# A change to a kernel

A Trainium2 kernel in raw Bass. Each change is traced through the code before it is run; then its result is given, and at the end why.

## The inputs

From the reference program:

~~~python
D_MODEL = 1024
BATCH = 1
SEQ = 512
DEPTH = 2
DEC_BATCH = 8
DEC_SEQ = 8
PAST_LEN = 4096
PAGE_SIZE = 128
D_MIX = D_MODEL
LRU_WIDTH = D_MIX // 4
LRU_BLOCKS = 4
LRU_BLOCK_W = LRU_WIDTH // LRU_BLOCKS
LRU_CONV_W = 4
LRU_C = 8.0
SC_WIDTH = D_MIX // 4
SC_CONV_W = 3
MLA_HEADS = 8
QK_NOPE = 64
QK_ROPE = 32
V_HEAD = (D_MIX - LRU_WIDTH - SC_WIDTH) // MLA_HEADS
Q_LORA = 256
KV_LORA = 128
ROPE_THETA = 10000.0
Q_BLOCK = 128
SM_SCALE = (QK_NOPE + QK_ROPE) ** -0.5
N_IN = 2 * LRU_WIDTH + 3 * SC_WIDTH + Q_LORA + KV_LORA + QK_ROPE
N_GROUPS = 4
EXPERTS_PER_GROUP = 4
N_EXPERTS = N_GROUPS * EXPERTS_PER_GROUP
TOP_K = 2
D_FF_EXPERT = D_MODEL // 4
ALPHA = (2 * DEPTH) ** 0.25
BETA = (8 * DEPTH) ** -0.25
LN_EPS = 1e-5
RMS_EPS = 1e-6
kernel_name = "hymba_rglru_sconv_mla_hmoe_step"
~~~

The reference program's inputs, by name, type and shape:

~~~text
x_prompt: float32 [1, 512, 1024]
x_sample: float32 [8, 8, 1024]
cache_ckv: float32 [2, 320, 128, 128]
cache_krope: float32 [2, 320, 128, 32]
state_lru_h: float32 [2, 8, 256]
state_lru_conv: float32 [2, 8, 3, 256]
state_sconv: float32 [2, 8, 2, 256]
page_table: int32 [8, 32]
w_in: float32 [2, 1024, 1696]
lru_conv_w: float32 [2, 4, 256]
lru_conv_b: float32 [2, 256]
lru_gate_x_w: float32 [2, 4, 64, 64]
lru_gate_x_b: float32 [2, 256]
lru_gate_a_w: float32 [2, 4, 64, 64]
lru_gate_a_b: float32 [2, 256]
lru_lambda: float32 [2, 256]
sc_conv_w: float32 [2, 3, 256]
q_norm_g: float32 [2, 256]
kv_norm_g: float32 [2, 128]
w_uq: float32 [2, 256, 768]
w_uk: float32 [2, 128, 8, 64]
w_uv: float32 [2, 128, 8, 64]
w_out: float32 [2, 1024, 1024]
ln_mix_g: float32 [2, 1024]
ln_mix_b: float32 [2, 1024]
router_group_w: float32 [2, 1024, 4]
router_group_b: float32 [2, 4]
router_expert_w: float32 [2, 1024, 16]
router_expert_b: float32 [2, 16]
w_gate: float32 [2, 16, 1024, 256]
w_up: float32 [2, 16, 1024, 256]
w_down: float32 [2, 16, 256, 1024]
ln_ffn_g: float32 [2, 1024]
ln_ffn_b: float32 [2, 1024]
~~~

## The kernel

This version passes the check below. Parts that the changes do not touch are left out, as marked.

~~~python
from contextlib import ExitStack
import numpy as np
import concourse.bass as bass
from concourse import mybir
F32 = mybir.dt.float32
I32 = mybir.dt.int32
ALU = mybir.AluOpType
ACT = mybir.ActivationFunctionType
AX = mybir.AxisListType.X
P = 128
D = 1024
DEPTH = 2
SEQ = 512
NB = 8
NS = 8
NTOK = SEQ + NB * NS
TILES = 5
KC = D // P
W = 256
NH, NOPE, ROPE, VH = 8, 64, 32, 64
QK = NOPE + ROPE
QL, R = 256, 128
PAST, PAGE = 4096, 128
KEYS_ROW = 8
ROWS_PAGE = PAGE // KEYS_ROW
PAGES_CH = P // ROWS_PAGE
CHUNKS = PAST // PAGE // PAGES_CH
NE, FF = 16, 256
C = 128
SCALE = QK ** -0.5
# ... lines 31 to 33 left out
OVER = 2 * NTOK // (C + 1)
SLOTS = (NE + OVER) * C
# ... lines 36 to 50 left out
def cols(t):
    return slice(P * t, P * t + rows(t))
# ... lines 53 to 56 left out
class Own:
    def __init__(self, eng, sem, base=0):
        self.eng, self.sem, self.base, self.n = eng, sem, base, 0
    def __call__(self, ins):
        self.n += 1
        ins.then_inc(self.sem, 1)
    def settle(self):
        self.eng.wait_ge(self.sem, self.base + self.n)
    def link(self, ins):
        self(ins)
        self.settle()
def build(nc, a, o):
    ctx = ExitStack()
    with ctx:
# ... lines 71 to 73 left out
        for name in ["x_loaded", "table_loaded", "const_loaded", "xs_zeroed", "arena_clear", "zero_ready",
                     "idx_base", "layer_end", "layer_go"]:
            lasting[name] = ctx.enter_context(nc.semaphore(name))
        x_loaded, table_loaded, const_loaded = (lasting[n] for n in ["x_loaded", "table_loaded", "const_loaded"])
        xs_zeroed, arena_clear, zero_ready = (lasting[n] for n in ["xs_zeroed", "arena_clear", "zero_ready"])
        idx_base, layer_end, layer_go = (lasting[n] for n in ["idx_base", "layer_end", "layer_go"])
        ring_loaded = [ctx.enter_context(nc.semaphore(f"ring_loaded{i}")) for i in range(RING)]
        kv_loaded = [ctx.enter_context(nc.semaphore(f"kv_loaded{i}")) for i in range(2 * CHUNKS)]
# ... lines 82 to 84 left out
        def sem(name):
            s = ctx.enter_context(nc.semaphore(name))
# ... lines 87 to 93 stand in the diff
        xt_made, xt_act, xt_dve = sem("xt_made"), sem("xt_act"), sem("xt_dve")
        fm_made, fm_act, fm_dve = sem("fm_made"), sem("fm_act"), sem("fm_dve")
# ... lines 96 to 106 left out
        s_made, s_taken, nm_ready, p_ready = sem("s_made"), sem("s_taken"), sem("nm_ready"), sem("p_ready")
        pt_made, pt_taken, pv_made, o_ready, ot_made, ot_taken = (
            sem("pt_made"), sem("pt_taken"), sem("pv_made"), sem("o_ready"), sem("ot_made"), sem("ot_taken"))
# ... lines 110 to 112 left out
        lat_made, lat_act, lat_dve = sem("lat_made"), sem("lat_act"), sem("lat_dve")
        sc_made, sc_taken = sem("sc_made"), sem("sc_taken")
# ... lines 115 to 120 stand in the diff
        rt_made, lg_ready, re_ready, le_ready, ree_ready = (
            sem("rt_made"), sem("lg_ready"), sem("re_ready"), sem("le_ready"), sem("ree_ready"))
# ... lines 123 to 135 left out
        X = sb("X", [P, TILES, D])
        xt_mem = sb("xt_mem", [P, KC * NTOK])
        ring = sb("ring", [P, RING, SLAB])
        catT = sb("catT", [P, KC, NTOK])
        CKV = sb("CKV", [P, TILES, R])
# ... lines 141 to 152 left out
        zero = sb("zero", [P, 256])
        arena = sb("arena", [P, 17800])
        small = sb("small", [P, 64])
        idx_f = sb("idx_f", [P, NB * CHUNKS])
        idx_i = sb("idx_i", [P, NB * CHUNKS], I32)
        idx_1 = sb("idx_1", [P, 2 * CHUNKS], I32)
        w12 = sb("w12", [P, 2, TILES])
        slot_i = sb("slot_i", [P, 2, TILES], I32)
        over_i = sb("over_i", [1, 1 + OVER], I32)
        PS = ctx.enter_context(nc.psum_tensor("PS", [P, 8, 512], F32))
        xT = xt_mem[:, :].rearrange("p (c t) -> p c t", c=KC)
# ... lines 164 to 169 stand in the diff
        ident = const[:, C_ID:C_ID + P]
        tri = const[:, C_TRI:C_TRI + P]
        ones = const[:, C_ONE:C_ONE + P]
        mask = const[:, C_MASK:C_MASK + SEQ]
        mask_new = const[0:NB * NS, C_NEW:C_NEW + NB * NH * NS]
# ... lines 175 to 182 left out
        table = arena[:, 512:768].bitcast(I32)
        at = [0]
        def take(n):
            at[0] += n
            assert at[0] <= 17800, at[0]
            return arena[:, at[0] - n:at[0]]
        def v3(ap, k):
            return ap.rearrange("p (a b) -> p a b", a=k)
        PT = v3(take(TILES * 416), TILES)
        cqT = v3(take(2 * NTOK), 2)
        Q = v3(take(2 * 768), 2)
        at[0] = 0
        KT = v3(take(NH * SEQ)[0:QK, :], NH)
        V = v3(take(4 * NH * VH), 4)
        lru_at = at[0]
        xa_pad, z_pad, XC, SI, SR, A, U = (v3(take(2 * LP), 2) for _ in range(7))
        ZC = U
        rope_tmp = v3(take(4 * 640), 4)
        junk = take(QL)
# ... lines 202 to 208 stand in the diff
        ropT = take(2 * 2 * P).rearrange("p (b k n) -> p b k n", b=2, k=2)
        QLb = take(NB * NH * NS).rearrange("p (b h s) -> p b h s", b=NB, h=NH)
# ... lines 211 to 217 stand in the diff
        XE = v3(take(2 * D), 2)
        XET = take(2 * D).rearrange("p (b k n) -> p b k n", b=2, k=KC)
        SG = v3(take(2 * 2 * C), 2)
        HT = take(2 * 2 * C).rearrange("p (b k n) -> p b k n", b=2, k=2)
        YE = v3(take(2 * D), 2)
        G = take(4 * D).rearrange("p (b k n) -> p b k n", b=2, k=2)
# ... lines 224 to 231 stand in the diff
        eps = sb("eps", [P, 2])
        HS = sb("HS", [P, 2, NB])
        xs = nc.dram_tensor("xs", (SLOTS, D), F32, kind="Internal").ap()
        ys = nc.dram_tensor("ys", (SLOTS, D), F32, kind="Internal").ap()
# ... lines 236 to 255 left out
        def _(sp):
            sp.dma_start(const[:, :], a["const"]).then_inc(const_loaded, 16)
            sp.dma_start(X[:, 0:4, :], a["x_prompt"].rearrange("a (t p) d -> p (a t) d", p=P)).then_inc(x_loaded, 16)
            sp.dma_start(X[0:64, 4, :], a["x_sample"].rearrange("b s d -> (b s) d")).then_inc(x_loaded, 16)
            def w_in_load(l, n):
# ... lines 261 to 271 stand in the diff
                def expert_load(e, slot, k):
                    src = lay(a[["w_gate", "w_up", "w_down"][k]], l)[bass.ds(e, 1)]
                    if k < 2:
                        src = src.rearrange("e (p c) f -> (e p) (c f)", c=KC)
# ... lines 276 to 285 left out
                    w_out_load(n)
# ... lines 287 to 292 stand in the diff
                sp.dma_start(lay(o["ckv_s"], l).rearrange("b s r -> (b s) r"), CKV[0:64, 4, :]).then_inc(out_stored, 16)
                sp.dma_start(lay(o["kr_s"], l).rearrange("b s r -> (b s) r"), KR[0:64, 4, :]).then_inc(out_stored, 16)
                sp.wait_ge(kn_made, NH)
                sp.dma_start(ln_rows, lay(a["ln_mix"], l).partition_broadcast(P)).then_inc(ln_loaded, 16)
# ... lines 297 to 304 left out
                sp.sem_inc(states_stored, 1)
# ... lines 306 to 310 left out
                sp.dma_start(ln_rows, lay(a["ln_ffn"], l).partition_broadcast(P)).then_inc(ln_loaded, 16)
# ... lines 312 to 314 left out
                def ye_store(e, q):
                    sp.wait_ge(ye_act, e + 1)
                    sp.wait_ge(ye_dve, e + 1)
                    sp.sem_inc(sp_held, 1)
                    sp.dma_start(ys.rearrange("(e s) d -> e s d", s=C)[bass.ds(e, 1)].rearrange("e s d -> (e s) d"),
                                 YE[:, q, :]).then_inc(ye_stored[q], 16)
                def moe_step(e, q, load_x=True, load_gu=True, load_dn=True):
                    if load_x:
                        sp.wait_ge(xet_made, 2 * e + 2)
                        sp.sem_inc(sp_held, 1)
                        xe_load(e + 2, q)
                    if load_gu:
                        sp.wait_ge(gu_made, e + 1)
                        sp.sem_inc(sp_held, 1)
# ... lines 329 to 350 left out
                for q in range(2):
                    sp.wait_ge(ye_stored[q], 16 * NE // 2)
                n_over = sp.value_load(over_i[0:1, 0:1], min_val=0, max_val=OVER)
                with sp.If(n_over > 0):
                    with sp.Fori(0, n_over) as i:
# ... lines 356 to 365 left out
                        sp.sem_inc(sp_held, 1)
# ... lines 367 to 369 left out
                        sp.sem_inc(sp_held, 1)
                sp.sem_inc(ov_done, 1)
# ... lines 372 to 375 left out
                sp.sem_inc(layer_end, 1)
                sp.wait_ge(layer_go, l + 1)
                sp.sem_inc(sp_held, 1)
            sp.dma_start(o["y_p"].rearrange("a (t p) d -> p (a t) d", p=P), X[:, 0:4, :]).then_inc(x_loaded, 16)
            sp.dma_start(o["y_s"].rearrange("b s d -> (b s) d"), X[0:64, 4, :]).then_inc(x_loaded, 16)
# ... lines 381 to 390 stand in the diff
                pool.wait_ge(states_stored, 1)
                pool.memset(QRB, 0.0).then_inc(qrb_zero, 1)
                def gather(b, q, g):
                    s = CHUNKS * q + g
                    pool.tensor_copy(idx_1[:, s:s + 1], idx_i[:, bass.ds(b * CHUNKS + g, 1)]).then_inc(slot_idx, 1)
                    pool.wait_ge(slot_idx, b * CHUNKS + g + 1)
                    pool.sem_inc(pool_held, 1)
# ... lines 398 to 404 left out
                with pool.Fori(0, NB // 2 - 1) as i:
                    for q in range(2):
                        for g in range(CHUNKS):
                            pool.wait_ge(pvl_made, (2 * i + q) * CHUNKS + g + 1)
# ... lines 409 to 414 left out
                pool.wait_ge(xs_zeroed, 32)
# ... lines 416 to 434 left out
                pool.sem_inc(pool_held, 1)
                pool.drain()
                pool.sem_clear(layer_range)
                pool.sem_inc(layer_go, 1)
        @block.scalar
        def _(act):
            act.wait_ge(const_loaded, 16)
            with act.Fori(0, DEPTH) as l:
# ... lines 443 to 445 left out
                act.dma_start(kvg[:, :], lay(a["kvg"], l).partition_broadcast(P)).then_inc(kvg_loaded, 16)
# ... lines 447 to 451 left out
                act.dma_start(rbias[:, :], lay(a["rbias"], l).partition_broadcast(P)).then_inc(rout_loaded, 16)
# ... lines 453 to 458 left out
                for m in range(2, 8):
                    act.wait_ge(fm_made, m + 1)
                    j = m % 2
                    if m < 6:
                        f = ACT.Gelu_apprx_tanh if m < 4 else ACT.Copy
# ... lines 464 to 471 stand in the diff
                    act.wait_ge(tm_made, t + 1)
                    act.activation(PT[0:rows(t), t, :], PS[0:rows(t), 4 + t % 4, 0:416], ACT.Copy).then_inc(tm_taken, 1)
                act.wait_ge(par_loaded, 16)
                for g in range(2):
                    for j in range(2):
                        n = 2 * g + j
                        act.wait_ge(gate_made, n + 1)
                        dst, bias = (SI, SR)[g], par[:, j, P_GXB + g:P_GXB + g + 1]
                        act.activation(dst[:, j, 0:512], PS[:, n % 2, :], ACT.Sigmoid, bias=bias)
                        act.activation(dst[:, j, 512:600], PS[:, 2 + n % 2, 0:88], ACT.Sigmoid, bias=bias).then_inc(gate_taken, 1)
                act.wait_ge(ssq_ready, 1)
                act.activation(RST, SSQ, ACT.Sqrt, bias=eps[:, 0:1]).then_inc(rms_ready, 1)
                for t in range(TILES):
                    act.wait_ge(kt_made, t + 1)
                    for k in range(2):
                        ins = act.activation(cqT[:, k, cols(t)], PS[:, t % 2, P * k:P * k + rows(t)], ACT.Identity,
                                             scale=par[:, k, P_QG:P_QG + 1])
# ... lines 489 to 491 left out
                act.activation(lam_t[:, 0:2], lam_t[:, 0:2], ACT.Ln, bias=1.0).then_inc(lam_ln, 1)
                def qt_copy(t):
# ... lines 494 to 496 left out
                    act.activation(dst, src, ACT.Copy).then_inc(qt_act, 1)
# ... lines 498 to 507 left out
                for h in range(NH):
                    act.wait_ge(kn_made, h + 1)
                    act.activation(KT[0:NOPE, h, :], PS[0:NOPE, h % 2, :], ACT.Copy).then_inc(kn_taken, 1)
                act.wait_ge(loga_ready, 1)
                act.activation(A[:, :, 0:600], SR[:, :, 0:600], ACT.Exp)
                act.activation(U[:, :, 0:600], SR[:, :, 0:600], ACT.Tanh, scale=-1.0).then_inc(expa_ready, 1)
                act.wait_ge(mult2_ready, 1)
                act.activation(U[:, :, 0:600], SR[:, :, 0:600], ACT.Sqrt).then_inc(mult_ready, 1)
                act.wait_ge(st_made, 1)
# ... lines 517 to 530 stand in the diff
                ot_copy(3)
# ... lines 532 to 567 stand in the diff
                    for t in range(TILES):
                        r = rows(t)
                        act.wait_ge(var_ready, n * TILES + t + 1)
                        act.activation(BN[0:r, t % 2, 14:15], BN[0:r, t % 2, 13:14], ACT.Sqrt, bias=eps[0:r, 1:2]
# ... lines 572 to 575 left out
                act.activation(rt[:, 100:120], rt[:, 100:120], ACT.Exp).then_inc(re_ready, 1)
                act.wait_ge(le_ready, 1)
                act.activation(rt[:, 240:260], rt[:, 240:260], ACT.Exp).then_inc(ree_ready, 1)
                act.wait_ge(scattered, l * (16 * 2 * TILES) + 16 * 2 * TILES)
                act.activation(X[:, 0:4, :], X[:, 0:4, :], ACT.Copy, scale=ALPHA)
                act.activation(X[0:64, 4, :], X[0:64, 4, :], ACT.Copy, scale=ALPHA).then_inc(ax_ready, 1)
                def xet_copy(e, q):
                    act.wait_ge(xet_made, 2 * e + 1)
                    act.activation(XET[:, q, 0:4, :], v3(PS[:, 0, :], 4), ACT.Copy).then_inc(xet_act, 1)
                def silu(e, q):
                    act.wait_ge(gu_made, e + 1)
                    act.activation(SG[:, q, :], PS[:, 2 + q, 0:2 * C], ACT.Silu).then_inc(silu_ready, 1)
                def ye_copy(e, q, wait_store):
# ... lines 589 to 591 left out
                    act.activation(YE[:, q, 0:512], PS[:, 4 + 2 * q, :], ACT.Copy).then_inc(ye_act, 1)
# ... lines 593 to 610 left out
                with act.If(n_over > 0):
                    with act.Fori(0, n_over) as i:
                        act.wait_ge(ov_pe, 3 * i + 1)
                        act.activation(XET[:, 0, 0:4, :], v3(PS[:, 0, :], 4), ACT.Copy).then_inc(ov_act, 1)
                        act.wait_ge(ov_pe, 3 * i + 2)
                        act.activation(SG[:, 0, :], PS[:, 2, 0:2 * C], ACT.Silu).then_inc(ov_act, 1)
                        act.wait_ge(ov_pe, 3 * i + 3)
                        act.wait_ge(ye_stored[0], 16 * NE // 2)
                        act.activation(YE[:, 0, 0:512], PS[:, 4, :], ACT.Copy).then_inc(ov_act, 1)
                stds(1)
                act.drain()
                act.sem_inc(layer_end, 1)
                act.wait_ge(layer_go, l + 1)
        @block.vector
        def _(dve):
            dve.memset(eps[:, 0:1], RMS_EPS).then_inc(idx_base, 1)
            dve.memset(eps[:, 1:2], LN_EPS).then_inc(idx_base, 1)
            dve.memset(small[:, :], 1.0).then_inc(idx_base, 1)
            dve.wait_ge(const_loaded, 16)
            dve.wait_ge(table_loaded, 16)
            dve.wait_ge(arena_clear, 1)
            pages = v3(arena[:, 0:256], NB * CHUNKS)
            dve.tensor_tensor(pages, v3(table, NB * CHUNKS), sel.unsqueeze(1).to_broadcast([P, NB * CHUNKS, PAGES_CH]),
                              ALU.mult).then_inc(idx_base, 1)
            dve.wait_ge(idx_base, 4)
            dve.tensor_reduce(idx_f[:, :], pages, AX, ALU.add).then_inc(idx_base, 1)
            dve.wait_ge(idx_base, 5)
            dve.tensor_scalar(idx_f[:, :], idx_f[:, :], float(ROWS_PAGE), p16, ALU.mult, ALU.add).then_inc(idx_base, 1)
            dve.wait_ge(idx_base, 6)
            layer_rows = float(a["cache"].shape[0] // DEPTH)
            with dve.Fori(0, DEPTH) as l:
# ... lines 642 to 659 left out
                for j in range(2):
                    dve.wait_ge(fm_made, j + 1)
                    dve.tensor_copy(xa_pad[:, j, 3:3 + SEQ], PS[:, j, :])
                    dve.tensor_copy(seg_a(xa_pad, j, 3, NS), v3(PS[:, 2 + j, 0:64], NB)).then_inc(fm_dve, 1)
# ... lines 664 to 693 left out
                for t in range(TILES):
                    r = rows(t)
                    dve.wait_ge(tm_taken, t + 1)
                    for k, (lo, n) in enumerate([(0, QL), (QL, R)]):
                        own.link(dve.tensor_tensor_reduce(out=junk[0:r, 0:n], in0=PT[0:r, t, lo:lo + n], in1=PT[0:r, t, lo:lo + n],
                                                          scale=1.0 / n, scalar=0.0, op0=ALU.mult, op1=ALU.add,
                                                          accum_out=SSQ[0:r, 2 * t + k:2 * t + k + 1]))
# ... lines 701 to 751 left out
                dve.tensor_copy(KT[NOPE:QK, :, :], KRT[:, 0:SEQ].unsqueeze(1).to_broadcast([ROPE, NH, SEQ])).then_inc(kr_ready, 1)
# ... lines 753 to 758 left out
                dve.sem_inc(loga_ready, 1)
# ... lines 760 to 765 left out
                for t in range(4):
                    dve.wait_ge(v_made, t + 1)
                    dve.tensor_copy(V[:, t, :], PS[:, 4 + t, :]).then_inc(v_taken, 1)
                dve.wait_ge(mult_ready, 1)
                own.link(dve.tensor_tensor(SI[:, :, 0:600], SI[:, :, 0:600], U[:, :, 0:600], ALU.mult))
                for j in range(2):
# ... lines 772 to 783 left out
                    own(dve.tensor_copy(v3(ST[:, j, ST_S + 2:NST], NB), seg_z(z_pad, j, NS, 2)))
                own.settle()
                dve.sem_inc(st_ready, 1)
                dve.wait_ge(st_made, 1)
                def pt_copy(i):
                    n = i // NH + 1
# ... lines 790 to 814 stand in the diff
                        o_scale(qb - 1)
# ... lines 816 to 824 left out
                                    QTs[NOPE:QK, :, :].rearrange("p h (b s) -> p b h s", b=NB)).then_inc(qrb_ready, 1)
# ... lines 826 to 848 stand in the diff
                        dve.tensor_tensor(s, s, mb.unsqueeze(1).to_broadcast([P, KEYS_ROW, 64]), ALU.subtract).then_inc(sub_ready, 1)
                    dve.tensor_tensor(PNs[0:64, :], SN[:, bass.ds(b * 64, 64)], mb[0:64, :], ALU.subtract).then_inc(sub_ready, 1)
                def back_4(b, q):
                    dve.wait_ge(exp_ready, b * (CHUNKS + 1) + CHUNKS)
# ... lines 853 to 862 stand in the diff
                    if back:
                        back_2(b - 1, 1 - q)
                    lat_copy(b, 2)
                    if back:
                        back_3(b - 1, 1 - q)
# ... lines 868 to 875 stand in the diff
                    step(2 * i + 2, 0)
# ... lines 877 to 882 stand in the diff
                    r, v, bn = rows(t), VV[0:rows(t), t % 2, :], BN[0:rows(t), t % 2, :]
# ... lines 884 to 891 left out
                for t in range(TILES):
# ... lines 893 to 895 left out
                    dve.scalar_tensor_tensor(out=VV[0:r, t % 2, :], in0=X[0:r, t, :], scalar=ALPHA,
                                             in1=PS[0:r, b:b + 2, :].rearrange("p a b -> p (a b)"),
                                             op0=ALU.mult, op1=ALU.add).then_inc(y_taken, 1)
# ... lines 899 to 1042 left out
        def _(pe):
            pe.wait_ge(const_loaded, 16)
            pe.wait_ge(x_loaded, 32)
            with pe.Fori(0, DEPTH) as l:
# ... lines 1047 to 1134 left out
                for h in range(NH):
                    if h >= 2:
                        pe.wait_ge(kn_taken, h - 1)
                    pe.matmul(PS[0:NOPE, h % 2, :], w_uk[:, NOPE * h:NOPE * h + NOPE], CKT[:, 0:SEQ], start=True, stop=True).then_inc(kn_made, 1)
                pe.wait_ge(uv_loaded, 16)
                pe.wait_ge(q_taken, TILES)
                for t in range(4):
                    pe.matmul(PS[:, 4 + t, :], CKT[:, cols(t)], w_uv[:, :], start=True, stop=True).then_inc(v_made, 1)
                pe.wait_ge(st_ready, 1)
                pe.wait_ge(qt_act, TILES)
                for j in range(2):
                    ins = pe.transpose(PS[0:NST, 2, P * j:P * j + P], ST[:, j, :], ident)
# ... lines 1147 to 1162 stand in the diff
                    if h == 0 and qb >= 2:
# ... lines 1164 to 1178 stand in the diff
                pe.wait_ge(v_taken, 4)
# ... lines 1180 to 1188 stand in the diff
                    if i % NH == 3 and i > NH:
                        turn_o(i // NH - 1)
# ... lines 1191 to 1196 left out
                pe.wait_ge(ot_taken, 4)
                pe.wait_ge(qrb_ready, 4)
                pe.wait_ge(ql_taken, 1)
                pe.matmul(PS[0:64, 7, :], CKT[:, SEQ:NTOK], QLb.rearrange("p b h s -> p (b h s)"), start=True, stop=False)
                pe.matmul(PS[0:64, 7, :], KRT[:, SEQ:NTOK], QRB[0:ROPE, :, 0, :], start=False, stop=True).then_inc(sn_made, 1)
# ... lines 1202 to 1221 stand in the diff
                    n = b * CHUNKS + g
                    pe.wait_ge(lat_act, 2 * n + 2)
                    pe.wait_ge(lat_dve, n + 1)
                    if not (isinstance(b, int) and b == 0 and g < 2):
                        pe.wait_ge(sc_taken, n - 1)
                    bank = PS[:, 5 + g % 2, :]
                    qr = QRB[:, bass.ds(b, 1), :, :].rearrange("p b k c -> p (b k c)")
                    ql = QLb[:, bass.ds(b, 1), :, :].rearrange("p b h s -> p (b h s)")
                    for h in range(2):
                        pe.matmul(bank[:, 256 * h:256 * h + 256], ropT[:, g % 2, h, :], qr, start=True, stop=True)
                        for k in range(4 * h, 4 * h + 4):
                            ins = pe.matmul(bank[:, 64 * k:64 * k + 64], latT[:, g % 2, k, :], ql, start=False, stop=True,
                                            skip_group_check=True)
                    ins.then_inc(sc_made, 1)
# ... lines 1236 to 1259 stand in the diff
                    score_kv(b, q, 0)
# ... lines 1261 to 1273 stand in the diff
                        weigh_kv(b - 1, 1 - q, 2)
                        weigh_kv(b - 1, 1 - q, 3)
                        weigh_new(b - 1, 1 - q)
                pe.wait_ge(sn_taken, 1)
                step(0, 0, back=False)
# ... lines 1279 to 1283 left out
                spread_max(NB - 1)
                for g in range(CHUNKS):
# ... lines 1286 to 1291 stand in the diff
                pe.wait_ge(yc_act, 1)
                pe.wait_ge(yc_dve, 1)
# ... lines 1294 to 1405 left out
    seen = (key // NS == col // 64) & (key % NS <= col % NS)
# ... lines 1407 to 1410 left out
    both = np.concatenate([np.cos(ang), np.sin(ang)], 1).reshape(TILES, P, 32)
# ... lines 1412 to 1469 left out
~~~

## The check

Each version is built for the chip and then run in the instruction-level simulator with its race detector on. The run must end, and the outputs must be finite and agree with the reference within bounds. A version can fail by a data race, a semaphore race, a deadlock, NaN or inf, wrong values, a read of memory that it has not written, or a refusal by the build. The simulator fills memory that was never written with NaN and refuses most reads of bytes that still belong to an earlier tile.

## Change 1, to the kernel above

~~~diff
--- before.py
+++ after.py
@@ -87,7 +87,7 @@
             per_layer.append(s)
             return s
         dve_own, act_own = sem("dve_own"), sem("act_own")
-        dve_back = sem("dve_back")
+        dve_back, dve_max = sem("dve_back"), sem("dve_max")
         pe_held, pool_held, sp_held = sem("pe_held"), sem("pool_held"), sem("sp_held")
         par_loaded, uq_loaded, uk_loaded, uv_loaded = sem("par_loaded"), sem("uq_loaded"), sem("uk_loaded"), sem("uv_loaded")
         gatew_loaded, rout_loaded, kvg_loaded, ln_loaded = sem("gatew_loaded"), sem("rout_loaded"), sem("kvg_loaded"), sem("ln_loaded")
@@ -115,6 +115,7 @@
         m1_ready, mt_made, md_ready, mb_made = sem("m1_ready"), sem("mt_made"), sem("md_ready"), sem("mb_made")
         sub_ready, exp_ready, ps_ready = sem("sub_ready"), sem("exp_ready"), sem("ps_ready")
         pvl_made, sum_made, ol_taken = sem("pvl_made"), sem("sum_made"), sem("ol_taken")
+        olt_made, olt_taken = sem("olt_made"), sem("olt_taken")
         yc_made, yc_act, yc_dve = sem("yc_made"), sem("yc_act"), sem("yc_dve")
         y_made, y_taken = sem("y_made"), sem("y_taken")
         var_ready, std_ready, g_ready, x_ready = sem("var_ready"), sem("std_ready"), sem("g_ready"), sem("x_ready")
@@ -164,6 +165,7 @@
         QTp = xt_mem[0:QK, 0:NH * SEQ].rearrange("p (h t) -> p h t", h=NH)
         QTs = xt_mem[0:QK, NH * SEQ:KC * NTOK].rearrange("p (h t) -> p h t", h=NH)
         S_sb = xt_mem[:, 0:2 * CHUNKS * 512].rearrange("p (b g c) -> p b g c", b=2, g=CHUNKS)
+        OL = xt_mem[:, NH * SEQ:KC * NTOK]
         w_uq = wq_mem[:, 0:2 * 768].rearrange("p (k n) -> p k n", k=2)
         w_uk = wq_mem[:, 2 * 768:2 * D]
         ln_rows = wq_mem[:, :].rearrange("p (a n) -> p a n", a=2)
@@ -202,7 +204,8 @@
         ST = v3(take(2 * NST), 2)
         ST2 = take(2 * P)[0:NST, :]
         at[0] = lru_at
-        S2, P2, PT2 = (v3(take(2 * 512), 2) for _ in range(3))
+        S2 = v3(take(3 * 512), 3)
+        P2, PT2 = (v3(take(2 * 512), 2) for _ in range(2))
         O2 = v3(take(2 * 512), 2)
         at[0] = 0
         latT = take(2 * KEYS_ROW * P).rearrange("p (b k n) -> p b k n", b=2, k=KEYS_ROW)
@@ -211,7 +214,7 @@
         QRB = take(NB * 4 * 64).rearrange("p (b k c) -> p b k c", b=NB, k=4)
         SN = take(NB * 64)[0:64, :]
         OLT = take(NH * 64).rearrange("p (h t) -> p h t", h=NH)
-        M1, MD, PS1, PN, RS, PNs, MB = (take(n) for n in (2 * 64, P, 2 * 64, 2 * 64, 64, 64, 64))
+        M1, MD, PS1, PN, M2, PNs, MB = (take(n) for n in (2 * 64, P, 2 * 64, 2 * 64, 2 * 64, 64, 64))
         KV = take(2 * CHUNKS * KEYS_ROW * (R + ROPE)).rearrange("p (s n) -> p s n", s=2 * CHUNKS)
         at[0] = 0
         VV = v3(take(2 * D), 2)
@@ -224,8 +227,8 @@
         rt = take(1200)
         SSQ, RST = small[:, 0:10], small[:, 10:20]
         sp8, lam_t = small[:, 20:22], small[:, 22:26]
-        MX, NM = small[:, 26:28], small[:, 28:30]
-        MC = small[0:64, 30:31]
+        MX, NM = small[:, 26:29], small[:, 29:32]
+        MC, RS = small[0:64, 32:33], small[0:64, 33:34]
         BN = sb("BN", [P, 2, 16])
         LSUM = sb("LSUM", [P, 4, NH])
         RL = sb("RL", [P, 4, NH])
@@ -261,11 +264,6 @@
                 sp.dma_start(slab(n % RING), lay(a["w_in"], l)[:, n, :]).then_inc(ring_loaded[n % RING], 16)
             for n in range(RING):
                 w_in_load(0, n)
-            sp.wait_ge(zero_ready, 1)
-            sp.dma_start(xs.rearrange("(p k) (j n) -> p (k j) n", p=P, n=256),
-                         zero[:, :].unsqueeze(1).to_broadcast([P, SLOTS // P * 4, 256])).then_inc(xs_zeroed, 16)
-            sp.dma_start(ys[NE * C:SLOTS, :].rearrange("(p k) (j n) -> p (k j) n", p=P, n=256),
-                         zero[:, :].unsqueeze(1).to_broadcast([P, OVER * C // P * 4, 256])).then_inc(xs_zeroed, 16)
             with sp.Fori(0, DEPTH) as l:
                 def w_out_load(n):
                     sp.dma_start(slab(2 + n), lay(a["w_out"], l)[:, n, :]).then_inc(ring_loaded[2 + n], 16)
@@ -287,6 +285,12 @@
                 sp.wait_ge(tm_made, TILES)
                 w_out_load(3)
                 expert_load(0, 0, 0)
+                with sp.If(l < 1):
+                    sp.wait_ge(zero_ready, 1)
+                    sp.dma_start(xs.rearrange("(p k) (j n) -> p (k j) n", p=P, n=256),
+                                 zero[:, :].unsqueeze(1).to_broadcast([P, SLOTS // P * 4, 256])).then_inc(xs_zeroed, 16)
+                    sp.dma_start(ys[NE * C:SLOTS, :].rearrange("(p k) (j n) -> p (k j) n", p=P, n=256),
+                                 zero[:, :].unsqueeze(1).to_broadcast([P, OVER * C // P * 4, 256])).then_inc(xs_zeroed, 16)
                 sp.wait_ge(norm_ready, TILES + 1)
                 sp.dma_start(lay(o["ckv_p"], l).rearrange("b (t p) r -> p (b t) r", p=P), CKV[:, 0:4, :]).then_inc(out_stored, 16)
                 sp.dma_start(lay(o["kr_p"], l).rearrange("b (t p) r -> p (b t) r", p=P), KR[:, 0:4, :]).then_inc(out_stored, 16)
@@ -381,10 +385,9 @@
             sp.wait_ge(x_loaded, 64)
         @block.gpsimd
         def _(pool):
+            pool.dma_start(table, a["page_table"].partition_broadcast(P)).then_inc(table_loaded, 16)
             pool.memset(zero[:, :], 0.0).then_inc(zero_ready, 1)
-            pool.memset(arena[:, :], 0.0).then_inc(arena_clear, 1)
-            pool.wait_ge(arena_clear, 1)
-            pool.dma_start(table, a["page_table"].partition_broadcast(P)).then_inc(table_loaded, 16)
+            pool.memset(PT[64:P, 4, :], 0.0).then_inc(arena_clear, 1)
             with pool.Fori(0, DEPTH) as l:
                 pool.wait_ge(ot_taken, 4)
                 pool.wait_ge(pt_made, 4 * NH)
@@ -464,8 +467,6 @@
                         act.activation(catT[:, m - 2, 0:SEQ], PS[:, m % 2, :], f)
                         act.activation(catT[:, m - 2, SEQ:NTOK], PS[:, 2 + m % 2, 0:64], f).then_inc(fm_act, 1)
                     else:
-                        if m == 6:
-                            act.wait_ge(arena_clear, 1)
                         act.activation(z_pad[:, j, 2:2 + SEQ], PS[:, m % 2, :], ACT.Copy)
                         act.activation(seg_z(z_pad, j, 2, NS), v3(PS[:, 2 + m % 2, 0:64], NB), ACT.Copy).then_inc(fm_act, 1)
                 for t in range(TILES):
@@ -517,14 +518,14 @@
                 act.activation(ST2, PS[0:NST, 2, 0:2 * P], ACT.Copy).then_inc(st_taken, 1)
                 def ot_copy(qb):
                     act.wait_ge(ot_made, qb + 1)
-                    act.activation(catT[:, 4:8, P * qb:P * qb + P], v3(PS[:, 6 + qb % 2, :], 4), ACT.Copy).then_inc(ot_taken, 1)
+                    act.activation(catT[:, 4:8, P * qb:P * qb + P], v3(PS[:, 7, :], 4), ACT.Copy).then_inc(ot_taken, 1)
                 for i in range(4 * NH):
                     qb, h = i // NH, i % NH
                     nk = P * (qb + 1)
                     act.wait_ge(nm_ready, i + 1)
                     if i >= 2:
                         act.wait_ge(pt_made, i - 1)
-                    act.activation(P2[:, i % 2, 0:nk], S2[:, i % 2, 0:nk], ACT.Exp, bias=NM[:, i % 2:i % 2 + 1], scale=SCALE,
+                    act.activation(P2[:, i % 2, 0:nk], S2[:, i % 3, 0:nk], ACT.Exp, bias=NM[:, i % 3:i % 3 + 1], scale=SCALE,
                                    accum_out=LSUM[:, qb, h:h + 1]).then_inc(p_ready, 1)
                     if h == 3 and qb > 0:
                         ot_copy(qb - 1)
@@ -532,36 +533,38 @@
                 def lat_copy(b, g):
                     n = b * CHUNKS + g
                     act.wait_ge(lat_made, n * 3 + 1)
+                    act.activation(ropT[:, g % 2, :, :], v3(PS[:, 4, 0:256], 2), ACT.Copy).then_inc(lat_act, 1)
+                    act.wait_ge(lat_made, n * 3 + 2)
                     act.activation(latT[:, g % 2, 0:4, :], v3(PS[:, 2 * (g % 2), :], 4), ACT.Copy).then_inc(lat_act, 1)
-                    act.wait_ge(lat_made, n * 3 + 3)
-                    act.activation(ropT[:, g % 2, :, :], v3(PS[:, 4, 0:256], 2), ACT.Copy
-                                   ).then_inc(lat_act, 1)
                 def sc_copy(b, q, g):
                     act.wait_ge(sc_made, b * CHUNKS + g + 1)
                     act.activation(S_sb[:, q, g, :], PS[:, 5 + g % 2, :], ACT.Copy).then_inc(sc_taken, 1)
-                def exps(b, q):
-                    for g in range(CHUNKS):
+                def exps(b, q, *chunks):
+                    for g in chunks:
                         act.wait_ge(sub_ready, b * (CHUNKS + 1) + g + 1)
-                        act.activation(S_sb[:, q, g, :], S_sb[:, q, g, :], ACT.Exp, scale=SCALE).then_inc(exp_ready, 1)
-                    act.wait_ge(sub_ready, b * (CHUNKS + 1) + CHUNKS + 1)
-                    act.activation(PN[0:64, 64 * q:64 * q + 64], PNs[0:64, :], ACT.Exp, scale=SCALE).then_inc(exp_ready, 1)
+                        if g < CHUNKS:
+                            act.activation(S_sb[:, q, g, :], S_sb[:, q, g, :], ACT.Exp, scale=SCALE).then_inc(exp_ready, 1)
+                        else:
+                            act.activation(PN[0:64, 64 * q:64 * q + 64], PNs[0:64, :], ACT.Exp, scale=SCALE).then_inc(exp_ready, 1)
                 def step(b, q, back=True):
                     lat_copy(b, 0)
                     lat_copy(b, 1)
                     sc_copy(b, q, 0)
                     lat_copy(b, 2)
+                    if back:
+                        exps(b - 1, 1 - q, 0, 1)
                     sc_copy(b, q, 1)
                     lat_copy(b, 3)
+                    if back:
+                        exps(b - 1, 1 - q, 2, 3, 4)
                     sc_copy(b, q, 2)
-                    if back:
-                        exps(b - 1, 1 - q)
                     sc_copy(b, q, 3)
                 step(0, 0, back=False)
                 with act.Fori(0, NB // 2 - 1) as i:
                     step(2 * i + 1, 1)
                     step(2 * i + 2, 0)
                 step(NB - 1, 1)
-                exps(NB - 1, 1)
+                exps(NB - 1, 1, 0, 1, 2, 3, 4)
                 act.wait_ge(yc_made, 1)
                 act.activation(catT[0:64, 4:8, SEQ:NTOK], v3(PS[0:64, 0, 0:256], 4), ACT.Copy).then_inc(yc_act, 1)
                 def stds(n):
@@ -790,25 +793,25 @@
                     dve.wait_ge(pt_made, i + 1)
                     if i >= 2:
                         dve.wait_ge(pv_made, i - 1)
-                    dve.tensor_copy(PT2[:, i % 2, 0:P * n], PS[:, 2 + i % 2, 0:P * n]).then_inc(pt_taken, 1)
+                    dve.tensor_copy(PT2[:, i % 2, 0:P * n], PS[:, 3 + i % 2, 0:P * n]).then_inc(pt_taken, 1)
                 def o_scale(qb):
                     dve.wait_ge(pv_made, NH * (qb + 1))
                     if qb >= 2:
                         dve.wait_ge(ot_made, qb - 1)
                     own.link(dve.reciprocal(RL[:, qb, :], LSUM[:, qb, :]))
-                    dve.tensor_tensor(v3(O2[:, qb % 2, :], NH), v3(PS[:, 4 + qb % 2, :], NH),
+                    dve.tensor_tensor(v3(O2[:, qb % 2, :], NH), v3(PS[:, 5 + qb % 2, :], NH),
                                       RL[:, qb, :].unsqueeze(2).to_broadcast([P, NH, VH]), ALU.mult).then_inc(o_ready, 1)
                 for i in range(4 * NH):
                     qb, h = i // NH, i % NH
                     nk = P * (qb + 1)
                     dve.wait_ge(s_made, i + 1)
-                    if i >= 2:
-                        dve.wait_ge(p_ready, i - 1)
-                    dve.tensor_tensor_reduce(out=S2[:, i % 2, 0:nk], in0=PS[:, i % 2, 0:nk], in1=mask[:, SEQ - nk:SEQ], scale=1.0,
-                                             scalar=-3e38, op0=ALU.add, op1=ALU.max, accum_out=MX[:, i % 2:i % 2 + 1]
+                    if i >= 3:
+                        dve.wait_ge(p_ready, i - 2)
+                    dve.tensor_tensor_reduce(out=S2[:, i % 3, 0:nk], in0=PS[:, i % 3, 0:nk], in1=mask[:, SEQ - nk:SEQ], scale=1.0,
+                                             scalar=-3e38, op0=ALU.add, op1=ALU.max, accum_out=MX[:, i % 3:i % 3 + 1]
                                              ).then_inc(s_taken, 1)
                     dve.wait_ge(s_taken, i + 1)
-                    dve.tensor_scalar(NM[:, i % 2:i % 2 + 1], MX[:, i % 2:i % 2 + 1], -SCALE, None, ALU.mult).then_inc(nm_ready, 1)
+                    dve.tensor_scalar(NM[:, i % 3:i % 3 + 1], MX[:, i % 3:i % 3 + 1], -SCALE, None, ALU.mult).then_inc(nm_ready, 1)
                     if i >= 1:
                         pt_copy(i - 1)
                     if h == 2 and qb > 0:
@@ -826,23 +829,29 @@
                 dve.wait_ge(sn_made, 1)
                 dve.tensor_tensor(SN, PS[0:64, 7, :], mask_new, ALU.add).then_inc(sn_taken, 1)
                 def lat_copy(b, g):
-                    dve.wait_ge(lat_made, (b * CHUNKS + g) * 3 + 2)
+                    dve.wait_ge(lat_made, (b * CHUNKS + g) * 3 + 3)
                     dve.tensor_copy(latT[:, g % 2, 4:8, :], v3(PS[:, 2 * (g % 2) + 1, :], 4)).then_inc(lat_dve, 1)
                 def back_1(b, q):
                     dve.wait_ge(sc_taken, b * CHUNKS + CHUNKS)
-                    chain = Own(dve, dve_back, b * 4)
-                    m1 = M1[:, 64 * q:64 * q + 64]
-                    chain.link(dve.tensor_reduce(m1, S_sb[:, q, :, :].rearrange("p g (k c) -> p c g k", c=64), mybir.AxisListType.XY, ALU.max))
+                    chain = Own(dve, dve_max, b * 3 + 1)
+                    m1, m2 = M1[:, 64 * q:64 * q + 64], M2[:, 64 * q:64 * q + 64]
+                    chain.link(dve.tensor_reduce(m1, S_sb[:, q, 3, :].rearrange("p (k c) -> p c k", c=64), AX, ALU.max))
+                    chain.link(dve.tensor_tensor(m1, m1, m2, ALU.max))
                     dve.tensor_tensor(m1[0:64, :], m1[0:64, :], SN[:, bass.ds(b * 64, 64)], ALU.max).then_inc(m1_ready, 1)
+                def back_0(b, q):
+                    dve.wait_ge(sc_taken, b * CHUNKS + CHUNKS - 1)
+                    chain = Own(dve, dve_max, b * 3)
+                    chain.link(dve.tensor_reduce(M2[:, 64 * q:64 * q + 64], S_sb[:, q, 0:3, :].rearrange("p g (k c) -> p c g k", c=64),
+                                                 mybir.AxisListType.XY, ALU.max))
                 def back_2(b, q):
-                    chain = Own(dve, dve_back, b * 4 + 1)
+                    chain = Own(dve, dve_back, b * 3)
                     dve.wait_ge(mt_made, b + 1)
-                    chain.link(dve.tensor_reduce(MC, PS[0:64, 7, 128:256], AX, ALU.max))
+                    chain.link(dve.tensor_reduce(MC, PS[0:64, 7, 256:384], AX, ALU.max))
                     dve.tensor_scalar(MD[0:64, :], ones[0:64, :], MC, None, ALU.mult).then_inc(md_ready, 1)
                 def back_3(b, q):
                     dve.wait_ge(mb_made, b + 1)
-                    chain = Own(dve, dve_back, b * 4 + 2)
-                    chain.link(dve.tensor_copy(MB, PS[:, 7, 256:320]))
+                    chain = Own(dve, dve_back, b * 3 + 1)
+                    chain.link(dve.tensor_copy(MB, PS[:, 7, 384:448]))
                     mb = MB
                     for g in range(CHUNKS):
                         s = v3(S_sb[:, q, g, :], KEYS_ROW)
@@ -853,10 +862,12 @@
                     dve.tensor_reduce(PS1[:, 64 * q:64 * q + 64], S_sb[:, q, :, :].rearrange("p g (k c) -> p c g k", c=64),
                                       mybir.AxisListType.XY, ALU.add).then_inc(ps_ready, 1)
                 def back_5(b, q):
-                    chain = Own(dve, dve_back, b * 4 + 3)
+                    chain = Own(dve, dve_back, b * 3 + 2)
                     dve.wait_ge(sum_made, b + 1)
-                    chain.link(dve.reciprocal(RS, PS[:, 7, 64:128]))
-                    dve.tensor_tensor(OLT[:, :, bass.ds(b * NS, NS)], v3(PS[:, 7, 0:64], NH), v3(RS, NH), ALU.mult).then_inc(ol_taken, 1)
+                    chain.link(dve.reciprocal(RS, PS[0:64, 7, 128:129]))
+                    dve.tensor_scalar(OL[64 * q:64 * q + 64, bass.ds((b // 2) * R, R)] if isinstance(b, int) else
+                                      OL[64 * q:64 * q + 64, bass.ds(b * (R // 2) - q * (R // 2), R)],
+                                      PS[0:64, 7, 0:R], RS, None, ALU.mult).then_inc(ol_taken, 1)
                 def step(b, q, back=True):
                     lat_copy(b, 0)
                     lat_copy(b, 1)
@@ -868,8 +879,10 @@
                     lat_copy(b, 3)
                     if back:
                         back_4(b - 1, 1 - q)
+                    back_0(b, q)
+                    back_1(b, q)
+                    if back:
                         back_5(b - 1, 1 - q)
-                    back_1(b, q)
                 step(0, 0, back=False)
                 with dve.Fori(0, NB // 2 - 1) as i:
                     step(2 * i + 1, 1)
@@ -877,6 +890,11 @@
                 step(NB - 1, 1)
                 for back in [back_2, back_3, back_4, back_5]:
                     back(NB - 1, 1)
+                dve.wait_ge(olt_made, 1)
+                for q in range(2):
+                    dve.tensor_copy(OLT.rearrange("p h (j q s) -> p j q h s", j=NB // 2, q=2)[:, :, q],
+                                    PS[:, 2, :].rearrange("p (j q h s) -> p j q h s", j=NB // 2, q=2, h=NH)[:, :, q]
+                                    ).then_inc(olt_taken, 1)
                 dve.wait_ge(yc_made, 1)
                 dve.tensor_copy(catT[64:P, 4:8, SEQ:NTOK], v3(PS[0:64, 1, 0:256], 4)).then_inc(yc_dve, 1)
                 def norm(n, t):
@@ -1147,16 +1165,16 @@
                 ins.then_inc(st_made, 1)
                 def scores(i):
                     qb, h = i // NH, i % NH
-                    if i >= 2:
-                        pe.wait_ge(s_taken, i - 1)
-                    pe.matmul(PS[:, i % 2, 0:P * (qb + 1)], QTp[:, h, cols(qb)], KT[:, h, 0:P * (qb + 1)], start=True, stop=True
+                    if i >= 3:
+                        pe.wait_ge(s_taken, i - 2)
+                    pe.matmul(PS[:, i % 3, 0:P * (qb + 1)], QTp[:, h, cols(qb)], KT[:, h, 0:P * (qb + 1)], start=True, stop=True
                               ).then_inc(s_made, 1)
                 def turn_p(i):
                     pe.wait_ge(p_ready, i + 1)
                     if i >= 2:
                         pe.wait_ge(pt_taken, i - 1)
                     for j in range(i // NH + 1):
-                        ins = pe.transpose(PS[:, 2 + i % 2, P * j:P * j + P], P2[:, i % 2, P * j:P * j + P], ident)
+                        ins = pe.transpose(PS[:, 3 + i % 2, P * j:P * j + P], P2[:, i % 2, P * j:P * j + P], ident)
                     ins.then_inc(pt_made, 1)
                 def weigh(i):
                     qb, h = i // NH, i % NH
@@ -1164,15 +1182,15 @@
                         pe.wait_ge(o_ready, qb - 1)
                     pe.wait_ge(pt_taken, i + 1)
                     for j in range(qb + 1):
-                        ins = pe.matmul(PS[:, 4 + qb % 2, VH * h:VH * h + VH], PT2[:, i % 2, P * j:P * j + P], V[:, j, VH * h:VH * h + VH],
+                        ins = pe.matmul(PS[:, 5 + qb % 2, VH * h:VH * h + VH], PT2[:, i % 2, P * j:P * j + P], V[:, j, VH * h:VH * h + VH],
                                         start=(j == 0), stop=(j == qb))
                     ins.then_inc(pv_made, 1)
                 def turn_o(qb):
                     pe.wait_ge(o_ready, qb + 1)
-                    if qb >= 2:
-                        pe.wait_ge(ot_taken, qb - 1)
+                    if qb >= 1:
+                        pe.wait_ge(ot_taken, qb)
                     for j in range(4):
-                        ins = pe.transpose(PS[:, 6 + qb % 2, P * j:P * j + P], O2[:, qb % 2, P * j:P * j + P], ident)
+                        ins = pe.transpose(PS[:, 7, P * j:P * j + P], O2[:, qb % 2, P * j:P * j + P], ident)
                     ins.then_inc(ot_made, 1)
                 pe.wait_ge(kn_taken, NH)
                 pe.wait_ge(kr_ready, 1)
@@ -1180,9 +1198,10 @@
                 pe.wait_ge(st_taken, 1)
                 pe.wait_ge(qt_dve, TILES)
                 scores(0)
+                scores(1)
                 for i in range(4 * NH):
-                    if i + 1 < 4 * NH:
-                        scores(i + 1)
+                    if i + 2 < 4 * NH:
+                        scores(i + 2)
                     turn_p(i)
                     if i >= 1:
                         weigh(i - 1)
@@ -1202,20 +1221,21 @@
                 def turn_kv(b, q, g):
                     n, s = b * CHUNKS + g, CHUNKS * q + g
                     pe.wait_ge(kv_loaded[s], l * (16 * NB // 2) + kv_count(b, q))
-                    if not (isinstance(b, int) and b == 0 and g < 2):
+                    first = isinstance(b, int) and b == 0
+                    lat = KV[:, s, 0:KEYS_ROW * R]
+                    rop = KV[:, s, KEYS_ROW * R:]
+                    if not (first and g == 0):
+                        pe.wait_ge(lat_act, 2 * n - 1)
+                    for k in range(2):
+                        ins = pe.transpose(PS[:, 4, P * k:P * k + P], rop[:, P * k:P * k + P], ident)
+                    ins.then_inc(lat_made, 1)
+                    if not (first and g < 2):
                         pe.wait_ge(lat_act, 2 * n - 2)
                         pe.wait_ge(lat_dve, n - 1)
-                    lat = KV[:, s, 0:KEYS_ROW * R]
-                    rop = KV[:, s, KEYS_ROW * R:]
                     for h in range(2):
                         for k in range(4):
                             ins = pe.transpose(PS[:, 2 * (g % 2) + h, P * k:P * k + P], lat[:, P * (4 * h + k):P * (4 * h + k) + P], ident)
                         ins.then_inc(lat_made, 1)
-                    if not (isinstance(b, int) and b == 0 and g == 0):
-                        pe.wait_ge(lat_act, 2 * n)
-                    for k in range(2):
-                        ins = pe.transpose(PS[:, 4, P * k:P * k + P], rop[:, P * k:P * k + P], ident)
-                    ins.then_inc(lat_made, 1)
                 def kv_count(b, q):
                     return 16 * (b // 2 + 1) if isinstance(b, int) else b * 8 + (16 - 8 * q)
                 def score_kv(b, q, g):
@@ -1236,24 +1256,24 @@
                 def turn_max(b, q):
                     pe.wait_ge(m1_ready, b + 1)
                     pe.sem_inc(pe_held, 1)
-                    pe.transpose(PS[0:64, 7, 128:256], M1[:, 64 * q:64 * q + 64], ident).then_inc(mt_made, 1)
+                    pe.transpose(PS[0:64, 7, 256:384], M1[:, 64 * q:64 * q + 64], ident).then_inc(mt_made, 1)
                 def spread_max(b):
                     pe.wait_ge(md_ready, b + 1)
-                    pe.matmul(PS[:, 7, 256:320], MD[0:64, :], ident[0:64, 0:64], start=True, stop=True).then_inc(mb_made, 1)
+                    pe.matmul(PS[:, 7, 384:448], MD[0:64, :], ident[0:64, 0:64], start=True, stop=True).then_inc(mb_made, 1)
                 def weigh_kv(b, q, g):
                     pe.wait_ge(exp_ready, b * (CHUNKS + 1) + g + 1)
                     lat = KV[:, CHUNKS * q + g, 0:KEYS_ROW * R]
                     for k in range(KEYS_ROW):
-                        ins = pe.matmul(PS[:, 7, 0:64], lat[:, P * k:P * k + P], S_sb[:, q, g, 64 * k:64 * k + 64],
+                        ins = pe.matmul(PS[0:64, 7, 0:R], S_sb[:, q, g, 64 * k:64 * k + 64], lat[:, P * k:P * k + P],
                                         start=(g == 0 and k == 0), stop=False)
                     ins.then_inc(pvl_made, 1)
                 def weigh_new(b, q):
                     pe.wait_ge(exp_ready, b * (CHUNKS + 1) + CHUNKS + 1)
                     pn = PN[0:64, 64 * q:64 * q + 64]
-                    pe.matmul(PS[:, 7, 0:64], CKV[0:64, 4, :], pn, start=False, stop=True)
+                    pe.matmul(PS[0:64, 7, 0:R], pn, CKV[0:64, 4, :], start=False, stop=True)
                     pe.wait_ge(ps_ready, b + 1)
-                    pe.matmul(PS[:, 7, 64:128], ones, PS1[:, 64 * q:64 * q + 64], start=True, stop=False)
-                    pe.matmul(PS[:, 7, 64:128], ones[0:64, :], pn, start=False, stop=True).then_inc(sum_made, 1)
+                    pe.matmul(PS[0:64, 7, 128:136], PS1[:, 64 * q:64 * q + 64], ones[:, 0:8], start=True, stop=False)
+                    pe.matmul(PS[0:64, 7, 128:136], pn, ones[0:64, 0:8], start=False, stop=True).then_inc(sum_made, 1)
                 def step(b, q, back=True):
                     turn_kv(b, q, 0)
                     turn_kv(b, q, 1)
@@ -1261,13 +1281,14 @@
                     if back:
                         turn_max(b - 1, 1 - q)
                     turn_kv(b, q, 2)
-                    score_kv(b, q, 1)
                     if back:
                         spread_max(b - 1)
+                    score_kv(b, q, 1)
                     turn_kv(b, q, 3)
+                    if back:
+                        weigh_kv(b - 1, 1 - q, 0)
                     score_kv(b, q, 2)
                     if back:
-                        weigh_kv(b - 1, 1 - q, 0)
                         weigh_kv(b - 1, 1 - q, 1)
                     score_kv(b, q, 3)
                     if back:
@@ -1286,6 +1307,10 @@
                     weigh_kv(NB - 1, 1, g)
                 weigh_new(NB - 1, 1)
                 pe.wait_ge(ol_taken, NB)
+                for j in range(NB // 2):
+                    ins = pe.transpose(PS[:, 2, P * j:P * j + P], OL[:, R * j:R * j + R], ident)
+                ins.then_inc(olt_made, 1)
+                pe.wait_ge(olt_taken, 2)
                 for h in range(NH):
                     ins = pe.matmul(PS[0:VH, h % 2, 64 * (h // 2):64 * (h // 2) + 64], w_uv[:, VH * h:VH * h + VH], OLT[:, h, :], start=True, stop=True)
                 ins.then_inc(yc_made, 1)
~~~

### Trace

1. The diff, hunk by hunk.
- New semaphores `dve_max`, `olt_made`, `olt_taken`.
- New view `OL` on `xt_mem`, columns 4096:4608.
- `S2` gets 3 slots; `RS` in the arena becomes `M2` (128 wide); `MX`, `NM` become 3 wide; `RS` moves to `small[0:64, 33:34]`.
- SP: zeroing of `xs`/`ys` moves inside the layer loop under `If(l < 1)`.
- Pool: the table DMA goes first; the whole-arena memset becomes `PT[64:P, 4, :]`.
- ACT: drops the `arena_clear` wait at m == 6; `ot_copy` reads bank 7; exp uses `i % 3`; `lat_copy` takes the rope first; `exps` is split.
- DVE: prompt banks shift (scores 0-2, PT 3-4, PV 5-6); `back_0` is new; `back_1` splits the max; bank 7 columns move; `back_5` writes `OL`; new `OLT` copies from bank 2.
- PE: matching banks; two scores in flight; `turn_kv` reordered; the PV and sum matmuls swap operands; `step` reordered; `OL` transposes into bank 2.

2. Removed arena memset. Which arena bytes were read only as zeros? The arena has 17800 columns; afterwards only `PT[64:P, 4, :]` (columns 1664:2080) is set. ACT writes `xa_pad`/`z_pad` partners at offsets 3 and 2, and `A`, `U`, `SR`, `SI` are used over `0:600`; `SI`/`SR` are written over 0:512 and 512:600. The writers of `xa_pad[:, j, 0:3]`, `z_pad[:, j, 0:2]` and `XC` are in lines left out. The clear ran once, before the loop, while the `Fori` body runs twice and later phases (`KV`, `XE`, `G`) reuse those columns from `at[0] = 0`. So layer 1 cannot rest on the zeros for values, which makes a per-layer writer necessary wherever the value counts. A read of a gap whose value is discarded stays possible and undecidable from the printed lines.

3. Pool start. The table is columns 512:768, `pages` 0:256, the new memset 1664:2080: disjoint. DVE still has `wait_ge(arena_clear, 1)` and `table_loaded`. The dropped ACT wait protected `z_pad` from the memset; `z_pad` starts past `lru_at` = 4096 + 2048, outside 1664:2080. ACT's t = 4 copy touches `PT[0:64, 4]` only. Closed by disjoint ranges.

4. Moved zeroing. Pool waits `xs_zeroed` 32 before the scatter, and both DMAs still add 16; `xs_zeroed` and `zero_ready` are lasting. An `sp.If` on a register is already in the printed code. The count is met in layer 0 and holds in layer 1.

5. Prompt attention counts. `scores(i)` into bank `i % 3` waits `s_taken >= i - 2`: i = 3 needs 1, the read of score 0; i = 31 needs 29, score 28, same bank 1. DVE rewrites `S2`/`NM` slot `i % 3` after `p_ready >= i - 2`: i = 3 needs exp 0. `turn_o(qb)` waits `ot_taken >= qb`, freeing bank 7. First uses of banks 0-1, 2 and 4-7 follow `kn_taken`, `st_taken`, `v_taken`; bank 3's earlier users are left out. `S2` grows by 512 columns: the region ends at 6144 + 4608 = 10752, under 17800.

6. `turn_kv` counts. `lat_made` now goes 3n+1 rope, 3n+2 and 3n+3 latent; ACT waits 3n+1, 3n+2, DVE 3n+3. `lat_act` goes 2n+1 rope, 2n+2 latent. Bank 4 rewrite at n = 1 waits 1, the rope copy of chunk 0. Latent rewrite at n = 2 waits `lat_act` 2 and `lat_dve` 1, both of chunk 0. `ropT` slot reuse at n follows `score_kv(n-2)` in PE order before `turn_kv(n)`; the Trainium skill, "PSUM — Partial Sum Buffer", states that matmuls start and complete in program order. Consistent.

7. DVE chain semaphore `dve_max`. `back_0`: base `b * 3`, one link, waits 3b+1. `back_1`: base `b * 3 + 1`, two links, waits 3b+2 and 3b+3. b = 0 ends at 3; b = 1 starts at base 3; b = 7 ends at 24. `dve_back`: bases 3b, 3b+1, 3b+2, one link each, in order `back_2`, `back_3`, `back_5`. Both add three per b, as the bases say.

8. Bank 7 and the written-bits. Does a `start=True` fall inside an open group? PE order in step b: `turn_max` (256:384), `spread_max` (384:448), then `weigh_kv(…, 0)` with start, through `weigh_new`'s first matmul with `stop=True`; only after that comes the start on 128:136. That start clears bits, not data, so 0:128 survives. No start sits between.

9. Bank 7 across engines. `turn_max(b-1)` writes bank 7 after `m1_ready >= b`. The old DVE order was `back_5(b-1)` then `back_1(b)`, so `m1_ready` also covered the DVE read of bank 7. The new order is `back_0(b)`, `back_1(b)`, `back_5(b-1)`. Run b = 1: DVE raises `m1_ready` to 2, then waits `sum_made >= 1` and reads `PS[0:64, 7, 128:129]` and `PS[0:64, 7, 0:R]` in `back_5(0)`. PE after `weigh_new(0)` enters step 2: `turn_kv(2,0,0)`, `turn_kv(2,0,1)`, `score_kv(2,0,0)`, then `turn_max(1)` writing `PS[0:64, 7, 256:384]`, same bank and quadrants. The old cover is gone; another is needed.

10. Looking for it. `score_kv` waits `dve`'s copy: `pe.wait_ge(lat_dve, n + 1)` with n = 8, so 9, the increment of `lat_copy(2, 0)`. On DVE that copy is the first instruction of step 2, directly after `back_5(0)`. The reciprocal is settled by `chain.link`. The `tensor_scalar` reading 0:128 carries `ol_taken`, which no printed PE line waits on inside the loop. The same page calls the VectorE queue strict FIFO, so the copy's completion follows the earlier read. Ordered through `lat_dve`; the later overwrite of 0:128 follows `md_ready` as well. The last step (b = 7) differs: after `weigh_new(6)` PE runs the tail, where `turn_max(7)` has no `score_kv` before it. It needs only `m1_ready >= 8`, raised before `back_5(6)`. Lines 1279 to 1283, which hold that call, are left out, and the diff changes nothing there. An `ol_taken` wait was not required there by the old order, and the diff adds none. On the printed waits, the PE write to bank 7, partitions 0:64, and DVE's reads in `back_5(6)`, both released by `weigh_new(6)`, are unordered. That page states that different columns of one bank and quadrant still collide.

11. `OL`. Offsets: b = 2i+1, q = 0 passes `b - 1` = 2i, giving 128i; q = 1 passes 2i+1, giving 128i + 64 - 64. All eight blocks are written before `ol_taken >= 8`. `OL` overlaps `QTs` only, last read before `qrb_ready`; `S_sb` ends at 4096. The write to partitions 64:128 from PSUM 0:64 has the pointer scalar in SBUF, one PSUM input: legal.

12. `OLT` copies. Transposed column 128j + 64q + 8h + s maps to `OLT[h, 16j + 8q + s]`, batch 2j+q. PE waits `olt_taken` 2. Bank 2 was last read before `lat_act` waits of `score_kv(7, 2)`. Correct.

13. Weighing. The unordered bank 7 pair at the tail (`turn_max(7)` against `back_5(6)`) is the fault the printed lines show, present on every schedule unless the omitted tail holds a wait. An unwritten arena read would come earlier but rests on unseen lines. A data race is the forecast.

Verdict before the run: it fails with a data race (chance of passing: 35 in 100).

### Result

The version failed with a data race.

~~~text
RaceCondition: Serialization hazard (Pool instruction with Q7 core 4 writing SBUF partitions 64-79 then Pool instruction with Q7 core 0 writing SBUF partitions 64-79): the earlier instruction is Pool instruction #6 and engine Pool is only synchronized with Pool instructions through #4 when the current instruction issues; two Q7 cores both reading, or both writing, the same 16 SBUF partitions at the same time can corrupt data and hang the Pool engine (seen on trn2 hardware). Make the Pool engine wait for the earlier instruction's completion before it issues the current one.
Earlier instruction:
I-435 :  PL Memset out=[dt.float32@zero_set:[[256, 128], [1, 256]]] mode=Const constant=0  update:S[zero_ready]++1
Current instruction:
I-436 :  PL Memset out=[dt.float32@arena_set+1140864:[[17800, 64], [1, 416]]] mode=Const constant=0  update:S[arena_clear]++1
~~~

## Trying a fix

The message pairs two Pool memsets on SBUF partitions 64-79. I-435 clears `zero` on 128 partitions, so Q7 core 4 writes 64-79. I-436 is `pool.memset(PT[64:P, 4, :], 0.0)`; cores count from its start partition 64, so core 0 writes 64-79. Nothing waits between them: Pool is synchronized through #4, the earlier memset is #6. The old whole-arena memset kept each core on its own partitions; its narrowing set off the fault. Disjoint columns, step 3's argument, do not help. Pool must wait for `zero_ready` before the second memset, which keeps the narrow clear. Separately, step 10's open pair needs cover: `turn_max(7)`, likely called in the left-out tail, against the bank 7 reads of `back_5(6)`. An `ol_taken` wait in `turn_max` supplies it.

~~~diff
--- before.py
+++ after.py
@@ -388,4 +388,5 @@
             pool.dma_start(table, a["page_table"].partition_broadcast(P)).then_inc(table_loaded, 16)
             pool.memset(zero[:, :], 0.0).then_inc(zero_ready, 1)
+            pool.wait_ge(zero_ready, 1)
             pool.memset(PT[64:P, 4, :], 0.0).then_inc(arena_clear, 1)
             with pool.Fori(0, DEPTH) as l:
@@ -1255,4 +1256,6 @@
                     ins.then_inc(sc_made, 1)
                 def turn_max(b, q):
+                    if isinstance(b, int):
+                        pe.wait_ge(ol_taken, b)
                     pe.wait_ge(m1_ready, b + 1)
                     pe.sem_inc(pe_held, 1)
~~~

`zero_ready` reaches 1 only when the first memset completes, so both core mappings are ordered. The later `QRB` memset follows `arena_clear` through DVE, PE and ACT. For b = 7 the new PE wait needs seven `ol_taken` increments; the seventh follows `weigh_new(6)`, earlier in PE order, so no deadlock. The eighth increment follows the wait through `mt_made`. The remaining risk is an unwritten arena gap that the old clear hid, or another unseen ordering. Chance of passing: 77 in 100.

The patched version passed the check.

The pass confirms the Pool wait: it makes I-436 follow I-435 and cures the fault on the bytes the change chose, though the patched version was not run on a chip. It gives up the overlap of the two memsets. The `ol_taken` wait rests on a left-out tail and is not proven: no run tested it alone. For `turn_max(6)` it repeats order that `lat_dve` already gives.

## Why change 1 failed

The deciding rule comes from the message: two Q7 cores must not both read, or both write, the same 16 partitions at once, even where the bytes are disjoint. Before the change both memsets started at partition 0, and that alone protected them, since no wait stood between them then either. On trn2 such an overlap has been seen to corrupt data and hang the engine; whether the two meet depends on timing, and this version was not run on a chip.

The trace in hindsight. The outcome was reached by a wrong cause: steps 10 and 13 blamed bank 7, not Pool.

Step 3, "Closed by disjoint ranges", is false: the neighbouring `zero` memset shares partitions with the narrowed one. Step 13, "the fault the printed lines show", is false: the Pool pair is printed too, and the run stopped there. Step 2, "ACT writes `xa_pad`", is false: `dve.tensor_copy` does. Step 12, "`lat_act` waits of `score_kv(7, 2)`", is false: ACT last reads bank 2 in the g = 3 copy, and the wait that covers it is the one of `score_kv(7, 3)`, `lat_act` 64. Step 11, "`OL` overlaps `QTs` only", is false as well: `xT` views all of `xt_mem`.

Steps 2, 5 and 10 rested on left-out lines, and so did step 11's claim about the last read of `QTs`. The patched version's pass in the simulator clears the unwritten-arena and bank 3 doubts. In it `turn_max(7)`, if the left-out tail calls it with a Python int, waits for seven `ol_taken` increments, the last from `back_5(6)`. Whether the bank 7 gap fails alone was not run.

To carry over. When a change adds a Pool compute instruction or moves its start partition, compare it with the earlier Pool instructions whose completion Pool has not yet waited for. Count the Q7 cores from the start partition of each operand. If two different cores would both read, or both write, the same 16 partitions, disjoint bytes do not close the check.
